# A change to a kernel

A Trainium2 kernel in raw Bass. Each change is traced through the code before it is run; then its result is given, and at the end why.

## The inputs

From the reference program:

~~~python
D_MODEL = 1024
BATCH = 1
SEQ = 256
DEPTH = 1
CHUNK = 64
SSM_INNER = 1024
SSM_HEAD_DIM = 64
SSM_HEADS = SSM_INNER // SSM_HEAD_DIM
SSM_GROUPS = 2
SSM_STATE = 128
SSM_CONV = 4
SSM_CONV_DIM = SSM_INNER + 2 * SSM_GROUPS * SSM_STATE
LRU_WIDTH = 1024
LRU_BLOCKS = 16
LRU_BLOCK = LRU_WIDTH // LRU_BLOCKS
LRU_CONV = 4
LRU_C = 8.0
FFN_DIM = 3072
FFN_CONV = 3
N_BRANCHES = 2
RMS_EPS = 1e-6
IN_SPLITS = (
    SSM_INNER,
    SSM_INNER + SSM_CONV_DIM,
    SSM_INNER + SSM_CONV_DIM + SSM_HEADS,
    SSM_INNER + SSM_CONV_DIM + SSM_HEADS + LRU_WIDTH,
    SSM_INNER + SSM_CONV_DIM + SSM_HEADS + 2 * LRU_WIDTH,
)
N_IN = SSM_INNER + SSM_CONV_DIM + SSM_HEADS + 2 * LRU_WIDTH + N_BRANCHES * D_MODEL
N_BRANCH = 4
BRANCH_W = D_MODEL // 2
DN_HEADS = 4
DN_DK = BRANCH_W // DN_HEADS
DN_DV = BRANCH_W // DN_HEADS
DN_CHUNK = 64
CONV_W = 4
GM_GROUPS = 4
GM_CH = BRANCH_W // GM_GROUPS
GM_CHUNK = 128
SW_HEADS = 8
SW_KV_HEADS = 2
SW_HD = BRANCH_W // SW_HEADS
def setup_inputs(seed=0):
    out = dict(first_inputs(seed))
    for name, value in second_inputs(seed + 1).items():
        if name != "x":
            out[name + "_2"] = value
    return out
def setup_inputs(seed=0):
    import zlib
    import numpy as np
    out = dict(_drawn_inputs(seed))
    spreads = {}
    factors = {'lru_br': 27.634,
     'lru_bi': 8.0,
     'gate_b': 7.344,
     'ffn_conv_b': 2.719,
     'norm_mem_2': 8.0,
     'gm_norm_2': 15.675,
     'sinks_2': 42.408,
     'a_log_2': 4.158,
     'dt_bias_2': 3.186,
     'dn_norm_2': 8.0,
     'spatial_b_2': 8.0}
    for name, (base, spread) in spreads.items():
        noise = np.random.default_rng([zlib.crc32(name.encode()), seed]).standard_normal(out[name].shape)
        drawn = base * np.exp(spread * noise) if base else spread * noise
        out[name] = __import__('jax').numpy.asarray(drawn.astype(out[name].dtype))
    for name, factor in factors.items():
        out[name] = (out[name] * factor).astype(out[name].dtype)
    return out
~~~

## The kernel

This version passes the check below. Parts that the changes do not touch are left out, as marked.

~~~python
from contextlib import ExitStack
import numpy as np
import concourse.bass as bass
from concourse import mybir
F = mybir.dt.float32
R = mybir.dt.float32r
BF = mybir.dt.bfloat16
I32 = mybir.dt.int32
ALU = mybir.AluOpType
ACT = mybir.ActivationFunctionType
AX = mybir.AxisListType
MUL, ADD, SUB, MAX, MIN = ALU.mult, ALU.add, ALU.subtract, ALU.max, ALU.min
P = 128
T = 256
# ... lines 15 to 45 left out
        for half in range(2):
# ... lines 47 to 76 left out
        for kind, half in STEPS[at]:
# ... lines 78 to 83 left out
        for half in range(2):
# ... lines 85 to 132 left out
class Tally:
    def __init__(self, sem):
        self.sem, self.n, self.at = sem, 0, {}
    def now(self, *event):
        self.n += 1
        self.at[event] = self.n
        return self.sem, 1
    def of(self, *event):
        return self.sem, self.at.get(event, 1) if Tally.counting else self.at[event]
    def also(self, *event):
        self.at[event] = self.n
    def last(self):
# ... lines 145 to 155 left out
FIRST, LAST = {}, {}
for _q, (_c, _u) in enumerate(UNITS):
    FIRST.setdefault(STREAM[_c][0], _q)
    LAST[STREAM[_c][0]] = _q
NR, NS = 5, 4
RAW_CHUNKS = {"xbc4": 0, "xbc5": 1, "xbc0": 2}
MIDDLE = [name for name, _, _ in STREAM[[s[0] for s in STREAM].index("dnq0"):[s[0] for s in STREAM].index("gt3_0_0")]]
class Walk:
    def __init__(self, split):
        self.split, self.q, self.split_to, self.t, self.lanes = split, 0, 0, 0, []
    def unit(self, ahead=NS - 1):
# ... lines 167 to 170 left out
    def ahead(self, q):
        while self.split_to <= q:
            if self.split_to != SPARE:
                self.split(self.split_to)
            self.split_to += 1
    def four(self, ticks):
        us = [self.unit(3 - j) for j in range(4)]
# ... lines 178 to 187 left out
    def until(self, t):
        while self.t < t:
            yield
# ... lines 191 to 245 left out
    before, had = {}, {}
    for name, b in bank.items():
        before[name] = had.get(b)
        had[b] = name
    return bank, before
BANK, BEFORE = bank_table()
# ... lines 252 to 274 left out
def build_program(nc, first, gates, ws, par, con, masks, bd, rows, swt, xin, xtok, min_, post, decay, gates2, out):
    ctx = ExitStack()
    with ctx:
# ... lines 278 to 285 left out
        PB = [ctx.enter_context(nc.psum_tensor(f"bank{i}", [P, 512], F)) for i in range(8)]
# ... lines 287 to 320 left out
        HX = sb("hx", [P, 2, 8, T], R)
        Hh, Hl = HX[:, 0, :, :], HX[:, 1, :, :]
        SM = sb("sm", [P, 394])
# ... lines 324 to 334 left out
        ROWR = ar(20, T)
        RAWX = (ar(21, 2, T), ar(23, 2, T), ar(12, 2, T))
# ... lines 337 to 381 left out
        U, S = ar(4, 2, 4, 128), ar(78, 4, 128)
        M2 = (ar(40, 2, 512), ar(48, 2, 512))
        GTH = (ar(27, 2, 512), ar(31, 2, 512))
# ... lines 385 to 395 left out
        dtc = cols_dt[:, 0:2, :]
        dtt = [SM[:, i:i + 32].rearrange("p (a b) -> p a b", a=2) for i in (160, 192, 224)]
# ... lines 398 to 406 left out
        def half(bank, j):
            return PB[bank][:, T * j:T * j + T]
        def two(bank):
            return PB[bank][:, :].rearrange("p (k t) -> p k t", k=2)
# ... lines 411 to 425 left out
        hi, lo, unit = tally("split_hi"), tally("split_lo"), tally("unit")
        a_xw, d_xw = tally("xw_hi"), tally("xw_lo")
        a_sq, d_add, p_norm, d_rs = tally("norm_square"), tally("norm_add"), tally("norm_sum"), tally("norm_rsqrt")
        d_f, a_hh, d_hl, g_hl = tally("normed"), tally("h_hi"), tally("h_lo"), tally("h_lo2")
        a_ev, d_ev = tally("evac_act"), tally("evac_dve")
        a_cv, d_cv, a_silu = tally("conv_first"), tally("conv_taps"), tally("conv_silu")
        d_const, a_const, g_const = tally("const_dve"), tally("const_act"), tally("const_pool")
        p_dt, a_dt, d_dt = tally("dt_pe"), tally("dt_act"), tally("dt_dve")
# ... lines 434 to 448 left out
        p_tok, d_acc, p_m2, a_m2 = tally("tokens_done"), tally("acc"), tally("merged2_turned"), tally("merged2_hi")
# ... lines 450 to 546 left out
        def pe_program(e):
            walk = Walk(lambda q: None)
            def mm(o, l, r, st=True, sp=True):
                return e.matmul(o, l, r, start=st, stop=sp, skip_group_check=True)
            def tr(o, i):
                return e.transpose(o, i, ident[0:i.shape[0], 0:i.shape[0]])
            def weights(q, a):
                return [w.rearrange("p (a b) -> p a b", a=a) for w in (high(q), low(q))]
            def high_ready(q):
                e.wait_ge(*hi.of(q))
            def low_ready(q):
                e.wait_ge(*lo.of(q))
            def bank_free(name):
                if BEFORE[name] is not None:
                    e.wait_ge(*evacuated(BEFORE[name]))
            def chunk(name, xh, xl, beside=()):
                b, n = BANK[name], LAST[name] - FIRST[name] + 1
                for j in range(n):
                    q = walk.unit()
                    wh, wl = weights(q, 8)
# ... lines 567 to 582 left out
                    for k in range(8):
# ... lines 584 to 588 left out
                        mm(half(b, j), wh[:, k, :], xl[:, k, :], False, False)
                    low_ready(q)
                    for k in range(8):
                        m = mm(half(b, j), wl[:, k, :], xh[:, k, :], False, k == 7)
                    m.then_inc(*unit.now(q))
                    walk.tick()
            def chunk_by_units(name, xh, xl, high_of, low_of):
                b = BANK[name]
                for j in range(2):
                    q = walk.unit(NS - 1 - j)
                    wh, wl = weights(q, 8)
                    high_ready(q)
                    if j == 0:
                        bank_free(name)
                    for k in range(8):
                        if j == 0:
                            high_of(k)
                        mm(half(b, j), wh[:, k, :], xh[:, k, :], k == 0, False)
                    low_ready(q)
                    for k in range(8):
                        mm(half(b, j), wl[:, k, :], xh[:, k, :], False, False)
                    for k in range(8):
                        if j == 0:
                            low_of(k)
                        m = mm(half(b, j), wh[:, k, :], xl[:, k, :], False, k == 7)
                    m.then_inc(*unit.now(q))
            def chunk_apart(name):
                for j in range(2):
                    q = walk.unit()
                    wh, wl = weights(q, 8)
                    high_ready(q)
                    bank_free((name, j))
                    b = BANK[name, j]
                    for k in range(8):
                        if k == 6:
                            walk.mid()
                        mm(two(b), wh[:, k, :], HX[:, :, k, :], k == 0, False)
                    low_ready(q)
                    for k in range(8):
                        m = mm(half(b, 1), wl[:, k, :], Hh[:, k, :], False, k == 7)
                    m.then_inc(*unit.now(q))
                    walk.tick()
            def chunk_by_k(name, xh, xl, high_of, low_of):
# ... lines 632 to 650 left out
            def turned(name, u, k0, xh, xl, first, last, tokens=(0, 1)):
                wh, wl = weights(u, 2)
                for tt in tokens:
                    if first:
                        bank_free((pair(name), tt))
                    o, sl = PB[BANK[pair(name), tt]][:, :], slice(128 * tt, 128 * tt + 128)
                    for kk in range(2):
                        mm(o, xh[:, k0 + kk, sl], wh[:, kk, :], first and kk == 0, False)
                        mm(o, xl[:, k0 + kk, sl], wh[:, kk, :], False, False)
                    if tt == tokens[0]:
                        low_ready(u)
                    for kk in range(2):
                        m = mm(o, xh[:, k0 + kk, sl], wl[:, kk, :], False, last and kk == 1)
                    if tt == 0 and last and len(tokens) == 2:
                        m.then_inc(*p_tok.now(name))
                    if tt == 0 and len(tokens) == 2:
                        walk.mid()
                return m
            def out_project(names, tag, xh, xl, ready, ticks):
                for n, name in enumerate(names[:2]):
                    for j in range(2):
# ... lines 672 to 674 left out
                        turned(name, u, 2 * j, xh, xl, j == 0, False).then_inc(*unit.now(u))
                    if n == 0:
                        yield
                us = walk.four(ticks)
                for tt in range(2):
                    for i, u in enumerate(us):
# ... lines 681 to 686 left out
                        elif i % 2 == 1:
                            m.then_inc(*p_tok.now(tag, 0, i // 2))
                yield
            def turn_tile(tt):
                e.wait_ge(*a_ns.of("scaled", "pre2", tt, 0))
                e.wait_ge(*d_ns.of("scaled", "pre2", tt, 1))
                if tt == 0:
                    for b in (0, 3):
                        bank_free(("turn", "pre2", b))
                for k in range(8):
                    m = tr(PB[TILE_BANK[tt][k // 4]][:, 128 * (k % 4):128 * (k % 4) + 128], XS[:, tt, 128 * k:128 * k + 128])
                m.then_inc(*p_ht.now("pre2", tt))
            def turn_rows(tag, tt):
                def turn():
                    e.wait_ge(*a_ns.of("scaled", tag, tt, 0))
                    e.wait_ge(*d_ns.of("scaled", tag, tt, 1))
# ... lines 703 to 734 left out
            def norm_spread(tag, bank):
                e.wait_ge(*d_rs.of(tag))
                spread(bank, 0, 0, True).then_inc(*p_norm.now(tag, "row"))
            def ssd_lane():
                yield from walk.until(3)
                e.wait_ge(*a_dt.of("raw"))
# ... lines 741 to 747 stand in the diff
                mm(PB[6][:, 32:48], INCL[:, :], adt[:, 0, :])
                mm(PB[6][:, 48:64], ones, adt[:, 0, :], True, False)
                mm(PB[6][:, 48:64], INCL[:, :], adt[:, 1, :], False, True)
                mm(PB[6][0:16, 64:192], adt[:, 0, :], INCL[:, :])
                mm(PB[6][0:16, 192:320], adt[:, 0, :], ones, True, False)
                mm(PB[6][0:16, 192:320], adt[:, 1, :], INCL[:, :], False, True).then_inc(*p_dt.now("cols"))
                for g in range(2):
# ... lines 755 to 757 left out
                    e.wait_ge(*(d_ssd.of("cb", 0) if g else d_ev.of("xbc0")))
# ... lines 759 to 768 left out
                def y_pair(t):
# ... lines 770 to 775 left out
                    else:
                        e.wait_ge(*d_dt.of("cols"))
# ... lines 778 to 1065 left out
            for i in range(4):
                if i % 2 == 0:
                    q = walk.unit()
                wh, wl = weights(q, 4)
# ... lines 1070 to 1132 left out
            def down_rows(u, j, tt):
                wh, wl = weights(u, 2)
# ... lines 1135 to 1141 left out
                for c in range(2):
                    m = mm(os[c], Fh(j)[:, sl], wl[:, c, :], False, j == 23)
                    if j == 23 and c == 0:
                        m.then_inc(*p_tok.now("fpost", tt, 0))
# ... lines 1146 to 1150 left out
            for j in range(24):
# ... lines 1152 to 1155 left out
                else:
                    chunk(f"fu{j}", Hh, Hl)
                if j % 2 == 1 and 3 <= j < 23:
                    down((j - 3) // 2)
            us = walk.four(3)
            for tt, i in ((0, 0), (0, 1), (1, 0), (0, 2), (0, 3), (1, 1), (1, 2), (1, 3)):
                if tt == 0:
                    high_ready(us[i])
                    e.wait_ge(*(d_fp.of("low") if i == 3 else g_fl.of(20 + i)))
                m = down_rows(us[i], 20 + i, tt)
                if tt == 1:
                    m.then_inc(*unit.now(us[i]))
                elif i == 3:
                    m.then_inc(*p_tok.now("fpost", 0, 1))
            for i in range(2):
                for j in range(2):
# ... lines 1172 to 1206 stand in the diff
                mm(PB[6][0:16, 0:T], BAS[:, k, :], Hh[:, k, :], k == 0, False)
                m = mm(PB[6][0:8, 0:T], BAS[:, k, 0:8], Hl[:, k, :], False, k == 7)
            m.then_inc(*p_rw.now("ba"))
            for i in range(6):
                chunk(f"dnq{i}", Hh, Hl)
            def rows_of_tokens(name):
                for i in range(2):
                    for j in range(2):
                        u = walk.unit()
                        high_ready(u)
                        turned(f"{name}{i}", u, 4 * i + 2 * j, Hh, Hl, i == 0 and j == 0, i == 1 and j == 1).then_inc(*unit.now(u))
                        walk.tick()
            rows_of_tokens("vv")
            for name in ("xmq0", "xmq1", "swq0", "swq1", "swkv", "xmz0", "xmz1"):
                chunk(name, Hh, Hl)
# ... lines 1222 to 1224 left out
            for at, n in enumerate(ORDER):
                yh, yl = BRB[at % 2]
                for kind, hf in STEPS[at]:
# ... lines 1228 to 1236 left out
                    for j in range(2 if kind == "up" else 0):
# ... lines 1238 to 1244 left out
                        turned(f"up{n}_{hf}", u, 2 * j, yh, yl, j == 0, j == 1).then_inc(*unit.now(u))
# ... lines 1246 to 1250 left out
        def act_program(e):
# ... lines 1252 to 1264 left out
            def chunk_done(name):
                e.wait_ge(*unit.of(LAST[name]))
            def conv_first(name, tiles, w, nt, taps, bias):
                for src, o, i in tiles:
                    if bias is None:
                        m = act(o, src, ACT.Copy, scale=pc(w, (taps - 1) * nt + i))
                    else:
                        m = act(o, src, ACT.Identity, scale=pc(w, (taps - 1) * nt + i), bias=pc(bias, i))
# ... lines 1273 to 1278 stand in the diff
                e.wait_ge(*ready)
                e.activation(o, src, ACT.Square, scale=1.0 / 32, accum_out=row_stats(kind, tt)[0][:, c:c + 1]).then_inc(*a_ns.now(tag, tt, c))
            def post_squares(tag, tt, c):
                squares(tag, 0, tt, c, PB[POST_BANK[tag][tt][c]][:, :], XS[:, tt, halves(c)], post_done(tag, tt, c))
            def x_squares(post, pre, tt, c):
                squares(pre, 1, tt, c, XT[:, tt, halves(c)], XS[:, tt, halves(c)], d_ns.of("x", post, tt, c))
            def root(tag, kind, tt):
                s, o, r, t, h, b = row_stats(kind, tt)
                e.wait_ge(*d_ns.of(tag, tt, "b"))
                e.wait_ge(*a_ns.of(tag, tt, 1))
                act(r, s[:, 1:2], ACT.Sqrt, bias=b).then_inc(*a_ns.now(tag, tt, "root"))
            def sqrt_table():
                act(SM[:, 392:393], ones[:, 0:1], ACT.Sqrt)
            def scaled(tag, tt):
                e.wait_ge(*d_ns.of(tag, tt, "rs"))
                act(XS[:, tt, halves(0)], XT[:, tt, halves(0)], ACT.Copy, scale=row_stats(1, tt)[1]).then_inc(*a_ns.now("scaled", tag, tt, 0))
            def tile_parts(tt, ks):
                for k in ks:
                    act(Hh[:, k, 128 * tt:128 * tt + 128], PB[TILE_BANK[tt][k // 4]][:, 128 * (k % 4):128 * (k % 4) + 128], ACT.Copy,
                        scale=pc("pre2", k)).then_inc(*a_hh.now("pre2", tt, k))
            def second_norm(q):
                post, pre = "fpost", "pre2"
                walk.ahead(q)
                post_squares(post, 0, 0)
                post_squares(post, 0, 1)
                root(post, 0, 0)
                walk.ahead(q + 2)
                post_squares(post, 1, 0)
                x_squares(post, pre, 0, 0)
                post_squares(post, 1, 1)
                root(post, 0, 1)
# ... lines 1310 to 1328 stand in the diff
                e.wait_ge(*unit.of(SPARE))
                act(BAS[:, :, 0:8], BAW, ACT.Copy).then_inc(*a_rw.now("w"))
            def token_norm(post, pre, q, between):
                kept, last, ready = 4, "mk1", q + 5
                post_squares(post, 0, 0)
                post_squares(post, 0, 1)
                root(post, 0, 0)
                walk.ahead(q + 1)
# ... lines 1337 to 1339 left out
                root(post, 0, 1)
                x_squares(post, pre, 0, 1)
                root(pre, 1, 0)
                walk.ahead(q + 2)
# ... lines 1344 to 1352 left out
                for k in range(8):
                    if k == kept:
                        chunk_done(last)
                    act(Hh[:, k, :], half(TURN_BANK[pre][k // 2], k % 2), ACT.Copy, scale=pc(pre, k)).then_inc(*a_hh.now(pre, k))
            def conv_lane():
                for i, t in T_SILU.items():
                    yield from walk.until(t)
                    e.wait_ge(*d_cv.of(f"xbc{i}"))
                    x2 = XBC[:, 2 * i:2 * i + 2, :]
                    act(x2, x2, ACT.Silu).then_inc(*a_silu.now(i))
                for j in range(24):
# ... lines 1364 to 1369 left out
                    if j >= 8:
                        e.wait_ge(*unit.of(LAST[f"fd{(j - 8) // 2}"]))
                    elif j == 0:
                        chunk_done("wo1_1")
# ... lines 1374 to 1382 left out
            def mem_evac(name, o, i):
                chunk_done(name)
                act(o[:, 2 * i:2 * i + 2, :], two(BANK[name]), ACT.Copy).then_inc(*a_ev.now(name))
            def ssd_lane():
# ... lines 1387 to 1393 stand in the diff
                for h in range(16):
                    yield from walk.until(T_HEAD + h)
                    e.wait_ge(*d_ssd.of("seg", h))
                    act(DEC[h % 8], DEC[h % 8], ACT.Exp).then_inc(*a_ssd.now("exp", h))
                for t in range(4):
                    yield from walk.until(46 + t)
                    sl = slice(2 * t, 2 * t + 2)
# ... lines 1401 to 1403 left out
            def lru_lane():
                yield from walk.until(19)
                e.wait_ge(*d_lru.of("abs"))
                act(lam[:, 1, :], lam[:, 1, :], ACT.Exp, scale=-1.0).then_inc(*a_lru.now("exp"))
                tr, ti = SC0, SC1
                for k in range(8):
                    yield from walk.until(T_LRU[k])
                    e.wait_ge(*p_lru.of(k))
                    if k == 0:
                        e.wait_ge(*d_hl.of("mix", 6))
# ... lines 1414 to 1425 left out
                act(XC[:, :, :], XC[:, :, :], ACT.Sqrt, scale=0.25).then_inc(*a_lru.now("root"))
# ... lines 1427 to 1437 left out
            def rows_lane():
# ... lines 1439 to 1447 left out
                act(bat[0], bat[0], ACT.Exp, scale=-1.0).then_inc(*a_rw.now("exp"))
# ... lines 1449 to 1453 left out
                e.wait_ge(*p_rw.of("rows"))
                act(r12, PB[6][0:12, 32:288], ACT.Copy).then_inc(*a_rw.now("rows"))
# ... lines 1456 to 1515 left out
            def gm_xm_lane():
# ... lines 1517 to 1531 left out
                for gp in range(2):
                    yield from walk.until(196 + 2 * gp)
                    e.wait_ge(*p_gm.of("t", gp))
                    act(BRB[1][0][:, 2 * gp:2 * gp + 2, :], two(7), ACT.Copy).then_inc(*a_br.now(1, gp))
# ... lines 1536 to 1548 left out
            e.wait_ge(*d_const.of("one"))
            act(SM[:, 392:393], SM[:, 392:393], ACT.Sqrt)
            e.wait_ge(s_first, 16)
            act(DTS[:, :, 0:16], DTX, ACT.Copy).then_inc(*a_dt.now("w"))
# ... lines 1553 to 1567 left out
            act(NW[:, 2, 0:2], NW[:, 1, 0:2], ACT.Sqrt).then_inc(*a_sq.now("mix", "root"))
# ... lines 1569 to 1574 left out
            def gates(i):
                walk.cols(f"g{i}", i == 0)
                chunk_done(f"g{i}")
                if i == 0:
                    e.wait_ge(*d_const.of("hb"))
                if i == 7:
                    e.wait_ge(*g_const.of("masks"))
                for j in range(2):
                    k = 2 * i + j
                    m = act(GG[:, k, :], half(BANK[f"g{i}"], j), ACT.Tanh, bias=hgb[:, k:k + 1], scale=0.5)
                m.then_inc(*a_ev.now(f"g{i}"))
            def xbc_first(i):
                name = f"xbc{i}"
                if name in RAW_CHUNKS:
                    e.wait_ge(*d_ev.of(name))
                    src = [RAWX[RAW_CHUNKS[name]][:, j, :] for j in range(2)]
                else:
# ... lines 1592 to 1602 stand in the diff
                xbc_first(i - 1)
                walk.cols(f"xbc{i}")
            for i in range(4):
                name = f"lx{i}"
# ... lines 1607 to 1609 left out
                chunk_done(name)
                conv_first(name, [(half(BANK[name], j), XC[:, 2 * i + j, :], 2 * i + j) for j in range(2)], "lcw", 8, 4, "lcb")
                walk.cols(f"z{i}")
                chunk_done(f"z{i}")
                act(ZS[:, 2 * i:2 * i + 2, :], two(BANK[f"z{i}"]), ACT.Tanh, scale=0.5).then_inc(*a_ev.now("tanh", f"z{i}"))
            for i in range(4):
                walk.cols(f"ly{i}")
                chunk_done(f"ly{i}")
                act(LY[:, 2 * i:2 * i + 2, :], two(BANK[f"ly{i}"]), ACT.Copy).then_inc(*a_ev.now(f"ly{i}"))
# ... lines 1619 to 1632 left out
            for i in range(4):
                walk.cols(f"ps{i}")
                e.wait_ge(*d_ev.of("sum", f"ps{i}"))
# ... lines 1636 to 1650 left out
            for j in range(24):
                name = f"fu{j}"
                walk.cols(name, j == 0)
                e.wait_ge(*(d_ev.of(name) if name in APART else unit.of(LAST[name])))
# ... lines 1655 to 1780 left out
        def dve_program(e):
# ... lines 1782 to 1790 left out
            def tt(o, a, b, op):
                return e.tensor_tensor(o, a, b, op)
# ... lines 1793 to 1799 left out
            def chunk_done(name):
                e.wait_ge(*unit.of(LAST[name]))
# ... lines 1802 to 1822 left out
            def newton(tag, rows3, n):
# ... lines 1824 to 1829 left out
                ts(v, v, -0.5, MUL).then_inc(*d_rs.now(tag, "half"))
                e.wait_ge(*d_rs.last())
                for r in range(3):
# ... lines 1833 to 1843 left out
                    else:
                        tt(t, o, o, MUL).then_inc(*d_rs.now(tag, "oo", r))
                        e.wait_ge(*d_rs.last())
                        tt(t, t, v, MUL).then_inc(*d_rs.now(tag, "t", r))
                        e.wait_ge(*d_rs.last())
                        stt(o, t, 1.5, o, ADD, MUL).then_inc(*(d_rs.now(tag) if r == 2 else d_rs.now(tag, "o", r)))
                        if r < 2:
                            e.wait_ge(*d_rs.last())
            def h_parts(tag, f, x, w, bank, between):
                e.wait_ge(*p_norm.of(tag, "row"))
                for k in range(9):
# ... lines 1855 to 1858 left out
                    if k % 2:
                        q = k - 1
                        e.wait_ge(*a_hh.of(tag, q))
                        tt(Hl[:, q, :], f[:, q, :], Hh[:, q, :].bitcast(F), SUB).then_inc(*d_hl.now(tag, q))
# ... lines 1863 to 1866 left out
            def row_rsqrt(tag, kind, tt):
                s, o, r, t, h, b = row_stats(kind, tt)
                e.wait_ge(*d_ns.of(tag, tt, "b"))
                e.wait_ge(*a_ns.of(tag, tt, 1))
                ts(h, s[:, 1:2], b, ADD, -0.5, MUL).then_inc(*d_ns.now(tag, tt, "half"))
                e.wait_ge(*a_ns.of(tag, tt, "root"))
                e.reciprocal(o, r).then_inc(*d_ns.now(tag, tt, "guess"))
                e.wait_ge(*d_ns.last())
                ts(t, o, o, MUL, h, MUL).then_inc(*d_ns.now(tag, tt, "t"))
                e.wait_ge(*d_ns.last())
                ts(o, t, 1.5, ADD, o, MUL).then_inc(*d_ns.now(tag, tt, "rs"))
                e.wait_ge(*d_ns.last())
# ... lines 1879 to 1884 left out
            def post_added(tag, tt):
                for c in range(2):
                    x = XT[:, tt, halves(c)]
                    e.wait_ge(*d_ns.of("weighted", tag, tt, c))
                    if (tag, tt, c) == ("post2", 1, 1):
                        for name, sl in ((("first",), slice(512, 768)), ((), slice(768, 1024))):
                            stt(XT[:, 1, sl], OT[:, 1, sl], row_stats(0, 1)[1], XT[:, 1, sl], MUL,
                                ADD).then_inc(*d_ns.now("x", tag, 1, 1, *name))
                        continue
                    stt(x, OT[:, tt, halves(c)], row_stats(0, tt)[1], x, MUL, ADD).then_inc(*d_ns.now("x", tag, tt, c))
            def scaled(tag, tt):
# ... lines 1896 to 1902 stand in the diff
            def second_norm(q):
                post, pre = "fpost", "pre2"
                walk.ahead(q)
                row_bias(post, 0, 0)
                weighted(post, 0, 0)
                weighted(post, 0, 1)
                row_rsqrt(post, 0, 0)
                post_added(post, 0)
                walk.ahead(q + 2)
                row_bias(post, 0, 1)
                weighted(post, 1, 0)
# ... lines 1914 to 1931 stand in the diff
                tt_(BAS[:, :, 8:16], BAW, BAS[:, :, 0:8].bitcast(F), SUB).then_inc(*d_rw.now("w"))
            def token_norm(post, pre, q):
                row_bias(post, 0, 0)
                weighted(post, 0, 0)
                weighted(post, 0, 1)
                row_rsqrt(post, 0, 0)
                post_added(post, 0)
                walk.ahead(q + 1)
# ... lines 1940 to 1943 left out
                row_rsqrt(post, 0, 1)
# ... lines 1945 to 1952 left out
                for k in range(8):
                    e.wait_ge(*a_hh.of(pre, k | 1))
                    stt(Hl[:, k, :], half(TURN_BANK[pre][k // 2], k % 2), pc(pre, k), Hh[:, k, :].bitcast(F), MUL, SUB).then_inc(*d_hl.now(pre, k))
            def softplus(done, t, x, o, tmp, exp):
                a, z, p = tmp
                ts(a, x, -1.0, MUL).then_inc(*done.now("neg"))
                e.wait_ge(*done.last())
                tt(a, a, x, MAX).then_inc(*done.now("abs"))
                yield from walk.until(t + 1)
                e.wait_ge(*exp)
                ts(z, a, 2.0, ADD).then_inc(*done.now("z"))
                e.wait_ge(*done.last())
                e.reciprocal(z, z).then_inc(*done.now("rz"))
                e.wait_ge(*done.last())
                tt(a, a, z, MUL).then_inc(*done.now("s"))
                e.wait_ge(*done.last())
                tt(z, a, a, MUL).then_inc(*done.now("s2"))
                e.wait_ge(*done.last())
                ts(p, z, 1.0 / 15, MUL).then_inc(*done.now("p", 15))
                yield from walk.until(t + 2)
                for c in (13, 11, 9, 7, 5, 3):
                    e.wait_ge(*done.last())
                    stt(p, p, 1.0 / c, z, ADD, MUL).then_inc(*done.now("p", c))
                e.wait_ge(*done.last())
                stt(p, p, 1.0, a, ADD, MUL).then_inc(*done.now("log"))
                ts(z, x, 0.0, MAX).then_inc(*done.now("relu"))
                e.wait_ge(*done.last())
                stt(o, p, 2.0, z, MUL, ADD).then_inc(*done.now("softplus"))
                e.wait_ge(*done.last())
            def ffn_lane():
# ... lines 1983 to 1988 left out
                    tt(FF[:, j % 2, :], FC[:, 2 * (j % 2), :], FC[:, 2 * (j % 2) + 1, :], MUL).then_inc(*d_fp.now(j))
                yield from walk.until(T_FU[23] + 2)
                e.wait_ge(*a_fh.of(23))
# ... lines 1992 to 2009 stand in the diff
                for g in range(2):
                    yield from walk.until(14 + g)
                    e.wait_ge(*p_ssd.of("cb", g))
# ... lines 2013 to 2017 left out
                e.wait_ge(*d_dt.of("cols"))
                for (q, hf), t in T_XDT.items():
                    yield from walk.until(t)
                    e.wait_ge(*p_ssd.of("xt", q, hf))
                    tt(XDT[:, hf, 8 * q:8 * q + 8, :], PB[3][:, :].rearrange("p (h e) -> p h e", h=8),
                       cols_dt[:, hf, 8 * q:8 * q + 8].unsqueeze(2).to_broadcast([P, 8, 64]), MUL).then_inc(*d_ssd.now("xdt", q, hf))
# ... lines 2024 to 2036 left out
                for h in range(16):
# ... lines 2038 to 2043 left out
                    e.wait_ge(*a_ssd.of("exp", h))
# ... lines 2045 to 2051 left out
                for t in range(4):
# ... lines 2053 to 2055 left out
                    e.wait_ge(*d_ev.of(f"z{t}"))
# ... lines 2057 to 2130 left out
            def dn_lane():
# ... lines 2132 to 2168 left out
                for p in range(2):
# ... lines 2170 to 2172 left out
                    kk = PB[v_of(f"kk{p}")][:, :].rearrange("p (h f w e) -> p h f w e", h=2, f=2, w=2)
# ... lines 2174 to 2305 left out
            def sw_lane():
# ... lines 2307 to 2311 left out
                for n, (i_, a_) in enumerate(SW_ORDER):
# ... lines 2313 to 2318 left out
                    e.wait_ge(*d_sw.last())
# ... lines 2320 to 2322 left out
                    e.wait_ge(*d_sw.last())
                    e.reciprocal(sm_, sm_).then_inc(*d_sw.now("recip", h))
                    e.wait_ge(*d_sw.last())
# ... lines 2326 to 2331 left out
                    e.wait_ge(*d_ev.of("swz1"))
# ... lines 2333 to 2335 left out
            e.memset(SM[:, 392:393], 1.0).then_inc(*d_const.now("one"))
            e.memset(SC1[:, 0, :], 0.0).then_inc(*d_const.now("warm"))
            e.wait_ge(*a_dt.of("w"))
            tt(DTS[:, :, 16:32], DTX, DTS[:, :, 0:16].bitcast(F), SUB).then_inc(*d_dt.now("w"))
# ... lines 2340 to 2360 left out
            ts(h, v, -0.5, MUL).then_inc(*d_rs.now("mix", "half"))
            e.wait_ge(*a_sq.of("mix", "root"))
            e.reciprocal(o, r).then_inc(*d_rs.now("mix", "guess"))
            e.wait_ge(*d_rs.last())
            tt(t, o, o, MUL).then_inc(*d_rs.now("mix", "oo"))
            e.wait_ge(*d_rs.last())
            tt(t, t, h, MUL).then_inc(*d_rs.now("mix", "t"))
            e.wait_ge(*d_rs.last())
# ... lines 2369 to 2375 left out
            walk.unit()
            e.tensor_copy(ROWR, PB[7][:, 0:T]).then_inc(*d_const.now("row"))
            e.wait_ge(s_par, 16)
            walk.tick()
# ... lines 2380 to 2401 stand in the diff
                name = f"lx{i}"
                walk.cols(name)
                if i == 0:
                    xbc_taps(3)
                taps(name, [(half(BANK[name], j), XC[:, 2 * i + j, :], 2 * i + j) for j in range(2)], "lcw", 8, 4)
# ... lines 2407 to 2409 left out
                stt(z2, z2, 1.0, two(BANK[f"z{i}"]), ADD, MUL).then_inc(*d_ev.now(f"z{i}"))
# ... lines 2411 to 2416 left out
            for i in range(4):
                walk.cols(f"pl{i}")
                if i == 2:
                    for k in range(0, 8, 2):
                        e.wait_ge(*a_ya.of(k))
                        tt(Hl[:, k, :], XBC[:, k, :], Hh[:, k, :].bitcast(F), SUB).then_inc(*d_ya.now(k))
                chunk_done(f"pl{i}")
                e.wait_ge(*a_ev.of(f"g{4 + i}"))
                stt(MP[:, 2 * i:2 * i + 2, :], GG[:, 8 + 2 * i:10 + 2 * i, :], 1.0, two(BANK[f"pl{i}"]), ADD, MUL).then_inc(*d_ev.now(f"pl{i}"))
            def merge(i):
# ... lines 2427 to 2429 left out
                stt(o, GG[:, 2 * i:2 * i + 2, :], 1.0, two(BANK[name]), ADD, MUL).then_inc(*d_ev.now(name))
                e.wait_ge(*d_ev.of(name))
                tt(o, o, MP[:, 2 * i:2 * i + 2, :], ADD).then_inc(*d_ev.now("sum", name))
# ... lines 2433 to 2443 left out
            e.wait_ge(*p_norm.of("mem", "row"))
# ... lines 2445 to 2455 left out
            for j in range(24):
                name = f"fu{j}"
                walk.cols(name, j == 0)
                if name in APART:
                    for i in range(2):
                        e.wait_ge(*unit.of(FIRST[name] + i))
                        m = e.tensor_reduce(FSUM[:, 2 * (j % 2) + i, :], two(BANK[name, i]).rearrange("p w t -> p t w"), AX.X, ADD)
                    m.then_inc(*d_ev.now(name))
# ... lines 2464 to 2498 left out
            for at, n in enumerate(ORDER):
                for kind, hf in STEPS[at]:
# ... lines 2501 to 2516 left out
                    for tk in range(2):
                        src, o, ga = PB[BANK[name, tk]][:, :], M2[hf][:, tk, :], GTH[hf][:, tk, :]
# ... lines 2519 to 2542 left out
            def tt(o, a, b, op):
                return e.tensor_tensor(o, a, b, op)
# ... lines 2545 to 2683 left out
def lay_out(i):
# ... lines 2685 to 2704 left out
    rows = lambda v: tiles(v[0]) if v[0].ndim == 1 else np.concatenate([tiles(r) for r in v[0]], 1)
# ... lines 2706 to 2749 left out
~~~

## The check

Each version is built for the chip and then run in the instruction-level simulator with its race detector on. The run must end, and the outputs must be finite and agree with the reference within bounds. A version can fail by a data race, a semaphore race, a deadlock, NaN or inf, wrong values, a read of memory that it has not written, or a refusal by the build. The simulator fills memory that was never written with NaN and refuses most reads of bytes that still belong to an earlier tile.

## Change 1, to the kernel above

~~~diff
--- before.py
+++ after.py
@@ -741,7 +741,7 @@
                 for hf in range(2):
                     m = mm(PB[6][:, 16 * hf:16 * hf + 16], dtr[:, 128 * hf:128 * hf + 128], cn("fold", 16)[0:32, :])
                 m.then_inc(*p_dt.now("raw"))
-                yield from walk.until(8)
+                yield from walk.until(10)
                 e.wait_ge(s_masks, 16)
                 e.wait_ge(*d_dt.of("adt"))
                 adt = dtt[2]
@@ -1172,35 +1172,66 @@
                     u = walk.unit()
                     high_ready(u)
                     e.wait_ge(*g_mh.of(2, 2 * i + j))
-                    for tt in range(2):
-                        m = turned(f"mk{2 + i}", u, 4 * i + 2 * j, Hh, Hl, i == 0 and j == 0, i == 1 and j == 1, (tt,))
-                        if i == 1 and j == 1 and tt == 0:
-                            m.then_inc(*p_tok.now("mk3"))
-                            turn_tile(0)
+                    if i == 1 and j == 1:
+                        wh, wl = weights(u, 2)
+                        rows = [(PB[BANK["mv", tt]][:, :], slice(128 * tt, 128 * tt + 128)) for tt in range(2)]
+                        for tt, (o, sl) in enumerate(rows):
+                            for k in (6, 7):
+                                mm(o, Hh[:, k, sl], wh[:, k - 6, :], False, False)
+                                mm(o, Hl[:, k, sl], wh[:, k - 6, :], False, False)
+                            if tt == 0:
+                                turn_tile(0)
+                        low_ready(u)
+                        for tt, (o, sl) in enumerate(rows):
+                            for k in (6, 7):
+                                m = mm(o, Hh[:, k, sl], wl[:, k - 6, :], False, k == 7)
+                            if tt == 0:
+                                m.then_inc(*p_tok.now("mk3"))
+                    else:
+                        for tt in range(2):
+                            m = turned(f"mk{2 + i}", u, 4 * i + 2 * j, Hh, Hl, i == 0 and j == 0, False, (tt,))
                     m.then_inc(*unit.now(u))
                     if i == 1:
                         walk.tick()
             turn_tile(1)
             us = walk.four(0)
-            for tt in range(2):
-                o, sl = PB[BANK["vu", tt]][:, :], slice(128 * tt, 128 * tt + 128)
-                bank_free(("vu", tt))
-                for i, u in enumerate(us):
-                    high_ready(u)
-                    e.wait_ge(*a_hh.of("pre2", tt, 2 * i + 1))
-                    for kk in range(2):
-                        mm(o, Hh[:, 2 * i + kk, sl], weights(u, 2)[0][:, kk, :], i == 0 and kk == 0, False)
-                    low_ready(u)
-                    for kk in range(2):
-                        mm(o, Hh[:, 2 * i + kk, sl], weights(u, 2)[1][:, kk, :], False, False)
-                for i, u in enumerate(us):
-                    e.wait_ge(*d_hl.of("pre2", tt, 2 * i + 1))
-                    for kk in range(2):
-                        m = mm(o, Hl[:, 2 * i + kk, sl], weights(u, 2)[0][:, kk, :], False, i == 3 and kk == 1)
-                    if tt == 1:
-                        m.then_inc(*unit.now(u))
-                if tt == 0:
-                    m.then_inc(*p_tok.now("vu1"))
+            vu = [(PB[BANK["vu", tt]][:, :], slice(128 * tt, 128 * tt + 128)) for tt in range(2)]
+            def vu_high(tt, i):
+                high_ready(us[i])
+                e.wait_ge(*a_hh.of("pre2", tt, 2 * i + 1))
+                for kk in range(2):
+                    mm(vu[tt][0], Hh[:, 2 * i + kk, vu[tt][1]], weights(us[i], 2)[0][:, kk, :], i == 0 and kk == 0, False)
+            def vu_low_weights(tt, i, last=False):
+                low_ready(us[i])
+                for kk in range(2):
+                    m = mm(vu[tt][0], Hh[:, 2 * i + kk, vu[tt][1]], weights(us[i], 2)[1][:, kk, :], False, last and kk == 1)
+                return m
+            def vu_low_rows(tt, i, last=False):
+                e.wait_ge(*d_hl.of("pre2", tt, 2 * i + 1))
+                for kk in range(2):
+                    m = mm(vu[tt][0], Hl[:, 2 * i + kk, vu[tt][1]], weights(us[i], 2)[0][:, kk, :], False, last and kk == 1)
+                return m
+            bank_free(("vu", 0))
+            vu_high(0, 0)
+            vu_low_weights(0, 0)
+            vu_high(0, 1)
+            vu_low_rows(0, 0)
+            vu_low_rows(0, 1)
+            vu_low_weights(0, 1)
+            vu_high(0, 2)
+            vu_low_rows(0, 2)
+            vu_high(0, 3)
+            vu_low_rows(0, 3)
+            vu_low_weights(0, 2)
+            bank_free(("vu", 1))
+            vu_high(1, 0)
+            vu_low_weights(0, 3, True).then_inc(*p_tok.now("vu1"))
+            vu_low_weights(1, 0)
+            for i in range(1, 4):
+                vu_high(1, i)
+                vu_low_weights(1, i)
+            for i in range(4):
+                vu_low_rows(1, i, i == 3).then_inc(*unit.now(us[i]))
             e.wait_ge(*d_rw.of("w"))
             e.wait_ge(*a_ev.of("free", "vu", 0))
             for k in range(8):
@@ -1273,6 +1304,8 @@
                 m.then_inc(*a_cv.now(name))
             def h_parts(tag, f):
                 for k in range(8):
+                    if k == 4:
+                        walk.ahead(FIRST["g0"])
                     e.wait_ge(*d_f.of(tag, k))
                     act(Hh[:, k, :], f[:, k, :], ACT.Copy).then_inc(*a_hh.now(tag, k))
             def squares(tag, kind, tt, c, src, o, ready):
@@ -1310,19 +1343,17 @@
                 x_squares(post, pre, 0, 1)
                 root(pre, 1, 0)
                 walk.ahead(q + 3)
+                scaled(pre, 0)
                 x_squares(post, pre, 1, 0)
                 x_squares(post, pre, 1, 1)
+                root(pre, 1, 1)
                 walk.ahead(q + 4)
-                scaled(pre, 0)
-                root(pre, 1, 1)
-                walk.ahead(q + 5)
                 scaled(pre, 1)
                 e.wait_ge(*p_ht.of(pre, 0))
-                tile_parts(0, range(6))
-                walk.ahead(q + 6)
+                tile_parts(0, range(4))
+                walk.ahead(q + 5)
                 chunk_done("mk3")
-                e.wait_ge(*d_hl.of(pre, 0, 5))
-                tile_parts(0, (6, 7))
+                tile_parts(0, range(4, 8))
                 walk.ahead(q + 7)
                 e.wait_ge(*p_ht.of(pre, 1))
                 tile_parts(1, range(8))
@@ -1387,7 +1418,7 @@
                 yield from walk.until(2)
                 e.wait_ge(*p_dt.of("dt"))
                 act(dtr, PB[6][0:32, 0:T], ACT.Copy).then_inc(*a_dt.now("raw"))
-                yield from walk.until(5)
+                yield from walk.until(7)
                 act(aneg, pc("alog", 0, 16), ACT.Exp).then_inc(*a_dt.now("a"))
                 e.wait_ge(*d_dt.of("abs"))
                 act(dtt[0], dtt[0], ACT.Exp, scale=-1.0).then_inc(*a_dt.now("exp"))
@@ -1592,11 +1623,12 @@
                     chunk_done(name)
                     src = [half(BANK[name], j) for j in range(2)]
                 conv_first(name, [(src[j], XBC[:, 2 * i + j, :], 2 * i + j) for j in range(2)], "cw", 12, 4, "cb")
-            walk.ahead(FIRST["xbc0"] + 4)
+            walk.ahead(FIRST["xbc0"] + 5)
             xbc_first(4)
             walk.cols("xbc0")
-            walk.ahead(LAST["g0"] + 2)
+            walk.ahead(LAST["g0"] + 3)
             xbc_first(5)
+            walk.ahead(LAST["g0"] + 5)
             gates(0)
             for i in range(1, 4):
                 gates(i)
@@ -1896,7 +1928,7 @@
                 ts(XS[:, tt, halves(1)], XT[:, tt, halves(1)], row_stats(1, tt)[1], MUL).then_inc(*d_ns.now("scaled", tag, tt, 1))
             def tile_lows(tt, ks):
                 for k in ks:
-                    e.wait_ge(*a_hh.of("pre2", tt, min(k | 3, 5) if tt == 0 and k < 6 else k | 3))
+                    e.wait_ge(*a_hh.of("pre2", tt, k | 3))
                     cols = slice(128 * tt, 128 * tt + 128)
                     stt(Hl[:, k, cols], PB[TILE_BANK[tt][k // 4]][:, 128 * (k % 4):128 * (k % 4) + 128], pc("pre2", k),
                         Hh[:, k, cols].bitcast(F), MUL, SUB).then_inc(*d_hl.now("pre2", tt, k))
@@ -1914,18 +1946,17 @@
                 row_bias(pre, 1, 0)
                 weighted(post, 1, 1)
                 row_rsqrt(post, 0, 1)
+                row_rsqrt(pre, 1, 0)
+                scaled(pre, 0)
                 post_added(post, 1)
                 walk.ahead(q + 3)
-                row_rsqrt(pre, 1, 0)
-                scaled(pre, 0)
                 row_bias(pre, 1, 1)
-                walk.ahead(q + 4)
                 row_rsqrt(pre, 1, 1)
                 scaled(pre, 1)
+                walk.ahead(q + 4)
+                tile_lows(0, range(4))
                 walk.ahead(q + 5)
-                tile_lows(0, range(6))
-                walk.ahead(q + 6)
-                tile_lows(0, (6, 7))
+                tile_lows(0, range(4, 8))
                 walk.ahead(q + 7)
                 tile_lows(1, range(8))
                 e.wait_ge(*a_rw.of("w"))
@@ -1992,18 +2023,18 @@
                 tt(YBl[:, 7, :], FF[:, 1, :], YBh[:, 7, :].bitcast(F), SUB).then_inc(*d_fp.now("low"))
                 yield
             def ssd_lane():
-                yield from walk.until(4)
+                yield from walk.until(6)
                 e.wait_ge(*p_dt.of("raw"))
                 e.wait_ge(*d_rs.of("mix"))
                 for hf in range(2):
                     m = stt(dtc[:, hf, :], PB[6][:, 16 * hf:16 * hf + 16], NW[:, 0, hf:hf + 1], pc("dtb", 0, 16), MUL, ADD)
                 m.then_inc(*d_dt.now("biased"))
                 e.wait_ge(*d_dt.last())
-                yield from softplus(d_dt, 4, dtc, dtc, dtt, a_dt.of("exp"))
+                yield from softplus(d_dt, 6, dtc, dtc, dtt, a_dt.of("exp"))
                 e.wait_ge(*a_dt.of("a"))
                 adt = dtt[2]
                 stt(adt, dtc, -1.0, aneg.unsqueeze(1).to_broadcast([P, 2, 16]), MUL, MUL).then_inc(*d_dt.now("adt"))
-                yield from walk.until(8)
+                yield from walk.until(10)
                 e.wait_ge(*p_dt.of("cols"))
                 e.tensor_copy(acs, PB[6][0:16, 64:320]).then_inc(*d_dt.now("acs"))
                 ts(cols_dt[:, 2:4, :], PB[6][:, 32:64].rearrange("p (a b) -> p a b", a=2), -1.0, MUL).then_inc(*d_dt.now("cols"))
@@ -2380,22 +2411,29 @@
             ts(hbr, pc("br", 0, 8), 0.5, MUL)
             ts(hbi, pc("bi", 0, 8), 0.5, MUL)
             ts(hgb, pc("gb", 0, 16), 0.5, MUL).then_inc(*d_const.now("hb"))
+            def xbc_normed(i):
+                name = f"xbc{i}"
+                chunk_done(name)
+                tt(RAWX[RAW_CHUNKS[name]], two(BANK[name]), ROWR.unsqueeze(1).to_broadcast([P, 2, T]),
+                   MUL).then_inc(*d_ev.now(name))
             def xbc_taps(i):
                 name = f"xbc{i}"
                 src = [half(BANK[name], j) for j in range(2)]
                 if name in RAW_CHUNKS:
-                    tmp = RAWX[RAW_CHUNKS[name]]
-                    chunk_done(name)
-                    tt(tmp, two(BANK[name]), ROWR.unsqueeze(1).to_broadcast([P, 2, T]), MUL).then_inc(*d_ev.now(name))
-                    src = [tmp[:, j, :] for j in range(2)]
+                    src = [RAWX[RAW_CHUNKS[name]][:, j, :] for j in range(2)]
                 taps(name, [(src[j], XBC[:, 2 * i + j, :], 2 * i + j) for j in range(2)], "cw", 12, 4, i == 0)
+            xbc_normed(4)
             walk.ahead(FIRST["xbc0"] + 4)
             xbc_taps(4)
             walk.cols("xbc0")
             walk.cols("g0", True)
+            xbc_normed(5)
+            walk.ahead(LAST["g0"] + 3)
             xbc_taps(5)
             for i in range(1, 4):
                 walk.cols(f"g{i}")
+                if i == 1:
+                    xbc_normed(0)
                 xbc_taps(i - 1)
                 walk.cols(f"xbc{i}")
             for i in range(4):
~~~

### Trace

1. Hunks in order.
- PE `ssd_lane`: the INCL products move from tick 8 to 10 (PB[6], `d_dt`, `p_dt`).
- PE mk3: the last unit is written out inline, with `turn_tile(0)` between its high and low products (banks `("mv",0/1)`, `p_tok`, `p_ht`). The vu block is reordered through `vu_high`, `vu_low_weights` and `vu_low_rows` (banks `("vu",0/1)`, `unit`, `p_tok`).
- ACT `h_parts`: `walk.ahead(FIRST["g0"])` at k == 4.
- ACT `second_norm`: `scaled` and `root` move, tile parts split 4 + 4, and the wait on `d_hl.of(pre, 0, 5)` goes.
- ACT `ssd_lane`: 5 becomes 7.
- ACT xbc and gates: splits go further ahead.
- DVE `tile_lows`: the wait becomes `k | 3`.
- DVE `second_norm`: reordered.
- DVE `ssd_lane`: 4 becomes 6, softplus 4 becomes 6, 8 becomes 10.
- DVE xbc: `xbc_normed` is taken out of `xbc_taps`.

2. Ticks. Is any producer left later than its consumer? DVE writes `abs` at tick 6; ACT `exp` is at 7; DVE waits for it at 6+1 = 7; the series and `adt` come at 8; PE waits for `adt` at 10; DVE waits for `cols` at 10. Each shown gap matches the old one (4, 5, 5, 6, 8, 8). PE's `raw` after `until(3)` and ACT's copy at 2 stay. The next DVE step is at 14+g. PB[6] columns 0:32 are read by DVE before `biased`, hence before `adt`, and PE writes PB[6] again only after waiting for `adt`. No bank overlap appears here.

3. mk3's last unit, i = 1, j = 1. Old k0 = 4·1+2·1 = 6, so Hh and Hl tiles 6, 7; the new code uses k in (6, 7) and `wh[:, k - 6]`. Per token there are 2 high and 2 low-row products, then 2 low-weight ones with stop at k == 7. No start flag, as before, since `first` was false. The other three units pass `last` False, which was already so. `p_tok.now("mk3")` sits on token 0's last matmul, `unit.now(u)` on token 1's. Nothing is dropped. `rows` becomes a local of `pe_program` and hides the argument; no printed PE line uses the argument. That `pair("mk3")` is "mv" is in left-out lines.

4. Can `turn_tile(0)` before `low_ready(u)` lock up? It needs ACT and DVE `scaled(pre, 0)`. On DVE that now precedes `post_added(post, 1)` and `walk.ahead(q + 3)`; on ACT it follows `walk.ahead(q + 3)`. DVE's `row_rsqrt(pre, 1, 0)` waits for ACT `root(pre, 1, 0)`, which follows `x_squares(0, 1)` and so needs `post_added(post, 0)`, long past on DVE. The bias from `row_bias(pre, 1, 0)` is also earlier. ACT `scaled(pre, 0)` needs "rs", issued before DVE's `post_added(post, 1)`; the next ACT work, `x_squares(1, 0)`, needs that `post_added`, which waits for nothing of ACT's later work. No cycle.

5. XS overwrites. ACT writes XS[:, 0, first half] in `x_squares(0, 0)` and again in `scaled`. The "rs" wait comes through `a_ns.of(pre, 0, 1)`, a later ACT increment, so the two are ordered. DVE's half was squared by `x_squares(0, 1)`, ordered by the same wait. Token 1's squares touch XS[:, 1] only.

6. Hh overwrites. `tile_parts(0, range(4))` writes tiles 0..3, columns 0:128, after `p_ht.of(pre, 0)`, now posted before mk3's low products. Which mk units read tiles 0..3? Only i = 0 (k0 = 0 and 2), issued before `turn_tile(0)`; the Trainium skill's tensor engine page states matmuls complete in program order. Tiles 6 and 7 are still being read then, but tiles 4..7 are written only after `chunk_done("mk3")`, on the unit's last matmul. Hl: DVE tiles 0..3 follow `a_hh` 3, tiles 4..7 follow `a_hh` 7, so the same orders cover them.

7. The removed wait `d_hl.of(pre, 0, 5)`. The Trainium skill's PSUM page makes an ACT read and a DVE read of one bank and quadrant a collision. Banks go by `k // 4`. ACT reads tiles 0..3 in the first bank; DVE waits `k | 3` = 3, so it starts when ACT has left it. ACT then reads tiles 4..7 in the second bank; DVE waits for 7. The old wait served the 6 + 2 split inside the second bank; with 4 + 4 it has no work left. `turn_tile(1)` writes with no evacuation wait at all, before and now; TILE_BANK is left out, so its distinctness is unseen, though the order there is not loosened.

8. vu sums. Token 0: high 0, low weights 0, high 1, rows 0, rows 1, weights 1, high 2, rows 2, high 3, rows 3, weights 2, weights 3 (stop, `p_tok`). All 12 groups occur once and start is on the first. Token 1: high and weights 0..3, then rows 0..3 with stop at 3. Each unit's increment is on `vu_low_rows(1, i)`, after every read of its high and low weights. Interleaving is across different banks, so no start flag clears the other's bits.

9. vu waits. Taking mk units as q..q+3 and vu as q+4..q+7 (the call to `second_norm` is left out): high 0 needs split q+4 on ACT, before `tile_parts(0, range(4))`. High 1 needs q+5, split after those parts, needing no vu unit. Rows 0 and 1 need tile lows 0..3; DVE does these after q+4. Weights 1 needs low q+5, next on DVE. High 2 and 3 need q+6 and q+7 after `chunk_done("mk3")`; with NS = 4, q+7 reuses q+3's slot, already finished. Rows 2 and 3 need lows 4..7, before DVE's `ahead(q + 7)`; weights 2 and 3 come after that. `bank_free(("vu", 1))` moved before `p_tok` "vu1"; its earlier tenant is in left-out lines. An evacuation by `tile_lows(1)` would need only `turn_tile(1)`, already issued.

10. `h_parts` at k == 4. With the order suggested by the walks (xbc4, xbc5, xbc0, g0), g0 is unit 6, reusing unit 2's slot. Does unit 2 need Hh, which ACT is still filling? RAW_CHUNKS names xbc4, xbc5 and xbc0, and their results are multiplied by ROWR after the matmul, so those products take un-normed input. DVE's `walk.unit()` before the ROWR copy already splits low parts ahead by its default NS - 1. The wait closes on those lines, as far as printed.

11. ACT's farther splits. Reaching `FIRST["xbc0"] + 5` = 9 needs unit 5, a raw chunk; low 5 is split on DVE before `xbc_normed(4)`. `LAST["g0"] + 3` = 10 needs unit 6; DVE needs no ACT conv of xbc5 before its own `ahead(10)`. `LAST["g0"] + 5` = 12 needs unit 8, the first of g1; its low part is in DVE's `ahead(8)`. g1's bank tenant is left out; xbc0 as tenant would look awkward, since `xbc_normed(0)` follows `walk.cols("g1")`.

12. `xbc_normed`. Chunks 4, 5, 0 each get one call before the matching `xbc_taps`, and ACT's `xbc_first` waits for the same `d_ev` name. For xbc5, DVE reaches `xbc_normed(5)` before `xbc_taps(5)`'s wait on ACT, so ACT's `xbc_first(5)` is released. RAWX slots stay 0, 1, 2; xbc4's write moves before some splits, and other tenants of `ar(21..24)` are left out. Operands are the old ones.

13. Weighing. No printed line gives a fault. The riskiest new access is `tile_parts(0, range(4))` and the DVE lows beside it, closed by the mk2-only reads of tiles 0..3 and by `k | 3` matching the bank split. The residue is a deadlock through unseen bank tenants in the farther splits. The forecast is a pass.

Verdict before the run: it passes the check (chance of passing: 83 in 100).

### Result

The version failed with a data race.

~~~text
RaceCondition: Single-core race (core 0)
READ(t_arena) without proper synchronization with prior op WRITE(t_arena) which is DVE instruction #43, but this READ is only synchronized with DVE instructions through #39.
Prior Instruction I-2397 : DVE TensorCopy out=[dt.float32@t_arena_set+5120:[[23040, 128], [1, 256]]] in=[dt.float32@bank7_set:[[512, 128], [1, 256]]]  update:S[s_const_dve]++1
Current Instruction I-2403 : DVE TensorTensor wait:S[s_unit]>=2 out=[dt.float32@t_arena_set+5376:[[23040, 128], [1, 512]]] in=[dt.float32@bank2_set:[[512, 128], [1, 512]], dt.float32@t_arena_set+5120:[[23040, 128], [0, 2], [1, 256]]] op=AluOpType.mult  update:S[s_evac_dve]++1
~~~

## Trying a fix

DVE's `e.tensor_copy(ROWR, PB[7][:, 0:T])`, instruction #43, writes the arena at 5120. I-2403, the multiply of `xbc_normed(4)`, reads those columns into 5376, `RAWX[0]`. Its own wait, `s_unit` >= 2, covers bank2, but leaves it synchronized with DVE only through #39. Before the change DVE's `ssd_lane`, at tick 4, stood between copy and multiply; its wait on `d_dt.last()` ordered them. The move of DVE's `ssd_lane` from tick 4 to 6 set the fault off: queue order alone does not make the copy's data visible. A repair must wait for the copy's completion. One wait on `d_const` before the first multiply serves all three; `"hb"`, the latest count there, includes `"row"`. Moving `xbc_normed(4)` back would undo the early multiply. Chunks 5 and 0 follow it.

~~~diff
--- before.py
+++ after.py
@@ -2423,4 +2423,5 @@
                     src = [RAWX[RAW_CHUNKS[name]][:, j, :] for j in range(2)]
                 taps(name, [(src[j], XBC[:, 2 * i + j, :], 2 * i + j) for j in range(2)], "cw", 12, 4, i == 0)
+            e.wait_ge(*d_const.of("hb"))
             xbc_normed(4)
             walk.ahead(FIRST["xbc0"] + 4)
~~~

The wait needs only increments already issued on DVE, including the copy's, so it orders the ROWR read and cannot deadlock; it changes no count. Later `d_const` increments would come after it. What remains is a second fault behind the first: a former tenant of `RAWX[0]` whose readers the earlier write no longer follows, a bank tenant in the farther splits, or a collision in the reordered second norm. A pass is more likely than not. Chance of passing: 77 in 100.

The patched version passed the check.

The run confirms that the missing order was the ROWR read's: with the wait on `"hb"` the check passes, though the patched version was not run on a chip. It cures the fault and keeps the early multiply, but also waits for the `hgb` write, which `xbc_normed` does not read; `"row"` names the needed write. No other printed place needs mending.

## Why change 1 failed

The rule, from the Trainium skill's VectorE page, is that order on one DVE queue does not make a read after a write safe; here a wait or an explicit drain has to cover the write. Before the change DVE's `ssd_lane`, at tick 4, met a wait that covers the copy ahead of the multiply.

On a chip harm is unlikely: the same page measured that one intervening DVE op removes the stale read, and the `ts` writes to `hbr`, `hbi` and `hgb` stand between the pair. That is a measurement, not a guaranteed order; not run here.

The trace in hindsight. Step 12 went wrong. It noted that xbc4's "write moves before some splits" and closed with "Operands are the old ones", checking the RAWX destination and the `d_ev` names but never asking which wait orders the ROWR read after its DVE write. The printed code showed the gap: `.then_inc(*d_const.now("row"))` on the copy, no printed DVE wait on `"row"`, and `xbc_normed(4)` with `chunk_done(name)` as its only wait. Step 10 cites "the ROWR copy" but uses it only for split timing. Step 13 therefore ranked the wrong access as riskiest, and its "No printed line gives a fault" is false; the patched version needed that one wait. The counts in steps 8 and 11 hold on recount.

To carry over. When a DVE read moves above a block of waits, list the waits still ahead of it and check that they cover the last write of each operand, directly or through another engine; order on the DVE queue alone does not.
